# A change to a kernel

A Trainium2 kernel in Tile. Each change is traced through the code before it is run; then its result is given, and at the end why.

## The inputs

From the reference program:

~~~python
D_MODEL = 2048
BATCH = 1
SEQ = 512
DEPTH = 1
N_HEADS = 8
N_KV_HEADS = 2
HEAD_DIM = 128
ATTN_WIDTH = N_HEADS * HEAD_DIM
KV_WIDTH = N_KV_HEADS * HEAD_DIM
Q_BLOCK = 128
ROPE_THETA = 10000.0
ROPE_PAIRS = HEAD_DIM // 4
GRID_W = 64
LRU_WIDTH = D_MODEL // 2
LRU_BLOCKS = 8
LRU_BW = LRU_WIDTH // LRU_BLOCKS
LRU_C = 8.0
CONV_W = 4
CONV_PAD = (2, 1)
MIX_WIDTH = ATTN_WIDTH + LRU_WIDTH
IN_WIDTH = ATTN_WIDTH + 2 * KV_WIDTH + ATTN_WIDTH + 2 * LRU_WIDTH
SPLITS = (ATTN_WIDTH,
          ATTN_WIDTH + KV_WIDTH,
          ATTN_WIDTH + 2 * KV_WIDTH,
          2 * ATTN_WIDTH + 2 * KV_WIDTH,
          2 * ATTN_WIDTH + 2 * KV_WIDTH + LRU_WIDTH)
EPS = 1e-6
kernel_name = "hymba_griffin_axialrope_hybrid_block"
_drawn_inputs = setup_inputs
def setup_inputs(seed: int = 0) -> dict:
    key = jax.random.key(seed)
    ks = jax.random.split(key, 16)
    f32 = jnp.float32
    x = jax.random.normal(ks[0], (BATCH, SEQ, D_MODEL), f32)
    norm_w = 1.0 + 0.02 * jax.random.normal(ks[1], (D_MODEL,), f32)
    w_in = jax.random.normal(ks[2], (D_MODEL, IN_WIDTH), f32) * D_MODEL ** -0.5
    q_norm_w = 1.0 + 0.02 * jax.random.normal(ks[3], (HEAD_DIM,), f32)
    k_norm_w = 1.0 + 0.02 * jax.random.normal(ks[4], (HEAD_DIM,), f32)
    conv_w = jax.random.normal(ks[5], (CONV_W, 1, LRU_WIDTH), f32) * CONV_W ** -0.5
    conv_b = 0.01 * jax.random.normal(ks[6], (LRU_WIDTH,), f32)
    lru_wa = jax.random.normal(ks[7], (2, LRU_BLOCKS, LRU_BW, LRU_BW), f32) * LRU_BW ** -0.5
    lru_ba = 0.01 * jax.random.normal(ks[8], (2, LRU_WIDTH), f32)
    lru_wx = jax.random.normal(ks[9], (2, LRU_BLOCKS, LRU_BW, LRU_BW), f32) * LRU_BW ** -0.5
    lru_bx = 0.01 * jax.random.normal(ks[10], (2, LRU_WIDTH), f32)
    u = jax.random.uniform(ks[11], (2, LRU_WIDTH), f32, minval=0.9, maxval=0.999)
    a0 = u ** (1.0 / LRU_C)
    lru_lambda = jnp.log(a0) - jnp.log1p(-a0)
    attn_norm_w = 1.0 + 0.02 * jax.random.normal(ks[12], (ATTN_WIDTH,), f32)
    lru_norm_w = 1.0 + 0.02 * jax.random.normal(ks[13], (LRU_WIDTH,), f32)
    w_out = jax.random.normal(ks[14], (MIX_WIDTH, D_MODEL), f32) * MIX_WIDTH ** -0.5
    return {"x": x, "norm_w": norm_w, "w_in": w_in, "q_norm_w": q_norm_w, "k_norm_w": k_norm_w,
            "conv_w": conv_w, "conv_b": conv_b, "lru_wa": lru_wa, "lru_ba": lru_ba,
            "lru_wx": lru_wx, "lru_bx": lru_bx, "lru_lambda": lru_lambda,
            "attn_norm_w": attn_norm_w, "lru_norm_w": lru_norm_w, "w_out": w_out}
def setup_inputs(seed=0):
    import zlib
    import numpy as np
    out = dict(_drawn_inputs(seed))
    spreads = {}
    factors = {'norm_w': 3.044,
     'q_norm_w': 7.885,
     'k_norm_w': 7.817,
     'lru_ba': 54.462,
     'lru_bx': 42.226,
     'attn_norm_w': 31.492,
     'lru_norm_w': 29.702,
     'conv_b': 3.218}
    for name, (base, spread) in spreads.items():
        noise = np.random.default_rng([zlib.crc32(name.encode()), seed]).standard_normal(out[name].shape)
        drawn = base * np.exp(spread * noise) if base else spread * noise
        out[name] = __import__('jax').numpy.asarray(drawn.astype(out[name].dtype))
    for name, factor in factors.items():
        out[name] = (out[name] * factor).astype(out[name].dtype)
    return out
~~~

## The kernel

This version passes the check below. Parts that the changes do not touch are left out, as marked.

~~~python
import itertools
from contextlib import ExitStack
import numpy as np
import concourse.bass as bass
import concourse.tile as tile
from concourse import mybir
from concourse._compat import with_exitstack
from concourse.masks import make_identity
F32 = mybir.dt.float32
F32R = mybir.dt.float32r
AF = mybir.ActivationFunctionType
ALU = mybir.AluOpType
AX = mybir.AxisListType
P = 128
SEQ = 512
DM = 2048
KT = DM // P
NT = SEQ // P
HD = 128
NH = 8
NKV = 2
G = NH // NKV
NB = 8
EPS = 1e-6
GRID_W = 64
ROPE_PAIRS = HD // 4
ROPE_THETA = 10000.0
LRU_K2, LRU_B4 = 12, 9
AHEAD = 600
SOON = 150
WARM, WARM2 = 12, 5
BEGIN, STEPS, LATE = 11, 2, 3
H = 256
B = 32
TURNED = 2
NQ = P // B
C_Q, C_K, C_GA, C_XR, C_GL = 0, 1024, 1536, 2560, 3584
R_CW, R_CB, R_BA, R_BX, R_LAM, R_AN, R_LN, R_END = 0, 32, 40, 56, 72, 88, 96, 104
@with_exitstack
def hybrid_kernel(
    ctx: ExitStack,
    tc: tile.TileContext,
    x: bass.AP,
    norm_w: bass.AP,
    w_in: bass.AP,
    q_norm_w: bass.AP,
    k_norm_w: bass.AP,
    conv_w: bass.AP,
    conv_b: bass.AP,
    lru_wa: bass.AP,
    lru_ba: bass.AP,
    lru_wx: bass.AP,
    lru_bx: bass.AP,
    lru_lambda: bass.AP,
    attn_norm_w: bass.AP,
    lru_norm_w: bass.AP,
    w_out: bass.AP,
    rope: bass.AP,
    out: bass.AP,
):
    nc = tc.nc
    xf = x.rearrange("b s d -> (b s) d")
    of = out.rearrange("b s d -> (b s) d")
    pools, order = {}, {"left": [], "right": []}
    def opened(name, side):
        pools[name] = tc.alloc_tile_pool(name=name, bufs=1, side=side, reuse_waits="tile")
        order[side].append(name)
        return pools[name]
    def closed(*names):
        for name in names:
            for side in order.values():
                if side and side[-1] == name:
                    side.pop()
                    pools.pop(name).release()
    cp = opened("cp", "left")
    wring = opened("wr", "left").ring(3 * 4096, name="wring")
    opened("xw", "left")
    opened("pad", "right").tile([P, 8], F32, name="pad")
    hring = opened("hq", "right").ring(8 * 2048, name="hring")
    aring = pools["hq"].ring(8 * 2048, name="aring")
    opened("lru", "right")
    ps = ctx.enter_context(tc.tile_pool(name="ps", bufs=4, space=bass.MemoryType.PSUM))
    dram = ctx.enter_context(tc.tile_pool(name="dram", bufs=1, space=bass.MemoryType.DRAM))
    cnt = [0]
    def nm(s):
        cnt[0] += 1
        return f"{s}_{cnt[0]}"
    def x2():
        return pools["xw"].tile([P, SEQ], F32R, tag="x2", bufs=32, name=nm("x2"))
    def k2(dt=F32, shape=(P, SEQ)):
        return pools["lru"].tile(list(shape), dt, tag="k2", bufs=LRU_K2, name=nm("k2"))
    def b4(dt=F32, shape=(P, 2, SEQ)):
        return pools["lru"].tile(list(shape), dt, tag="b4", bufs=LRU_B4, name=nm("b4"))
    def at(tag, bufs, shape, dt=F32):
        return pools["att"].tile([P, *shape], dt, tag=tag, bufs=bufs, name=nm(tag))
    def ev(dt=F32):
        for pool, n in (("lru", 4), ("qkv", 4), ("fin", 4)):
            if pool in pools:
                return pools[pool].tile([P, SEQ], dt, tag="ev", bufs=n, name=nm("ev"))
    def pj():
        return ps.tile([P, SEQ], F32, tag="pj", name=nm("pj"))
    def mm():
        return ps.tile([P, SEQ], F32, tag="mm", name=nm("mm"))
    def const(shape, name, dt=F32):
        return cp.tile(list(shape), dt, tag=name, name=name)
    def f(ap):
        return ap.bitcast(F32)
    def mm3(acc, lh, ll, rh, rl, start, stop):
        nc.tensor.matmul(acc, lh, rh, start=start, stop=False)
        nc.tensor.matmul(acc, lh, rl, start=False, stop=False)
        nc.tensor.matmul(acc, ll, rh, start=False, stop=stop)
    ones = const([P, P], "ones")
    nc.vector.memset(ones, 1.0)
    s0 = ExitStack()
    s0.enter_context(tc.manual_schedule(engines={mybir.EngineType.Pool}))
    ident = const([P, P], "ident")
    make_identity(nc, ident)
    ones_r = const([P, P], "ones_r", F32R)
    nc.gpsimd.memset(f(ones_r), 1.0)
    nhalf = const([P, 48], "nhalf")
    nc.gpsimd.memset(nhalf, -0.5)
    both_ = const([P, P], "both")
    half = P // 2
    nc.gpsimd.tensor_add(both_[:, :half], ident[:, :half], ident[:, half:])
    nc.gpsimd.tensor_copy(both_[:, half:], both_[:, :half])
    s0.close()
    nw_st = const([KT, P], "nw_st")
    vec_st = const([R_END, P], "vec_st")
    def vec_load():
        for lo, src in (
            (R_CW, conv_w.rearrange("t o (n p) -> (t o n) p", p=P)),
            (R_CB, conv_b.rearrange("(n p) -> n p", p=P)),
            (R_BA, lru_ba.rearrange("d (n p) -> (d n) p", p=P)),
            (R_BX, lru_bx.rearrange("d (n p) -> (d n) p", p=P)),
            (R_LAM, lru_lambda.rearrange("d (n p) -> (d n) p", p=P)),
            (R_AN, attn_norm_w.rearrange("(n p) -> n p", p=P)),
            (R_LN, lru_norm_w.rearrange("(n p) -> n p", p=P)),
        ):
            nc.gpsimd.dma_start(vec_st[lo : lo + src.shape[0], :], src)
    nw = const([P, KT], "nw")
    vec = const([P, R_END], "vec")
    def columns(dst, src):
        n = src.shape[0]
        pt = mm()
        nc.tensor.transpose(pt[:, :n], src, ident[:n, :n])
        with tc.high_priority():
            nc.vector.tensor_copy(dst, pt[:, :n])
    def v1(r):
        return vec[:, r : r + 1]
    loads_done, held = {}, []
    def wraw(w, r0, c0, nk=1, queue=nc.sync):
        raw = wring.tile([P, 2, SEQ], F32, name=nm("wr"))
        src = w[r0 : r0 + 2 * P, c0 : c0 + SEQ].rearrange("(k p) e -> p k e", p=P)
        for k in range(nk):
            ks = slice(k * 2 // nk, (k + 1) * 2 // nk)
            with behind(held[:1]):
                loads_done[queue] = queue.dma_start(raw[:, ks, :], src[:, ks, :]).ins
            yield raw
    turn_of, split_done = [0], {}
    def wsplit(raw, k, copy=nc.scalar.copy):
        turn_of[0] += k
        pool = pools["wx" if "wx" in pools and turn_of[0] % 2 else "xw"]
        hi = pool.tile([P, SEQ], F32R, tag="wh", bufs=4, name=nm("wh"))
        lo = pool.tile([P, SEQ], F32R, tag="wl", bufs=4, name=nm("wl"))
        with behind(held[1:]):
            done = (
                copy(hi, raw[:, k, :]).ins,
                nc.vector.tensor_sub(lo, raw[:, k, :], f(hi)).ins,
            )
        split_done[-1] = split_done[turn_of[0] - k] = done
        return hi, lo
    def wload(w, r0, c0):
        with tc.high_priority(AHEAD):
            (raw,) = wraw(w, r0, c0)
            return [wsplit(raw, k) for k in range(2)]
    xh, xl = [None] * KT, [None] * KT
    ssq = const([P, NT, KT // 2], "ssq")
    def xload(c, nk=1):
        xc = b4(shape=(P, NT, 2 * P))
        for k in range(nk):
            ks = slice(k * 2 * P // nk, (k + 1) * 2 * P // nk)
            cs = slice(c * 2 * P + ks.start, c * 2 * P + ks.stop)
            nc.sync.dma_start(xc[:, :, ks], xf[:, cs].rearrange("(t p) d -> p t d", p=P))
            yield xc
    def behind(those):
        stack = ExitStack()
        for ins in those:
            stack.enter_context(tc.issue_after(ins))
        return stack
    def xturn(xc, kk, then=None):
        pt = mm()
        for t in range(NT):
            ks = slice(kk % 2 * P, (kk % 2 + 1) * P)
            nc.tensor.transpose(pt[:, t * P : (t + 1) * P], xc[:, t, ks], ident)
        if then:
            then()
        xh[kk], xl[kk] = x2(), x2()
        yield
        nc.scalar.activation(xh[kk], pt, AF.Identity, scale=nw[:, kk : kk + 1])
        yield
        nc.vector.scalar_tensor_tensor(
            xl[kk], pt, nw[:, kk : kk + 1], f(xh[kk]), op0=ALU.mult, op1=ALU.subtract
        )
        yield
    def xsquare(xc, c):
        for t in range(NT):
            if c >= TURNED:
                nc.scalar.activation(
                    xc[:, t, :], xc[:, t, :], AF.Square, accum_out=ssq[:, t, c : c + 1]
                )
            else:
                nc.vector.scalar_tensor_tensor(
                    xc[:, t, :], xc[:, t, :], 1.0, xc[:, t, :], op0=ALU.mult, op1=ALU.mult,
                    accum_out=ssq[:, t, c : c + 1],
                )
            if t % 2:
                yield
    def blocks(u, t, src):
        nc.vector.transpose(
            u[:, :, :, t, :].rearrange("p b k r -> p k b r"),
            src.rearrange("p (k b c) -> p k b c", k=2, c=B),
        )
    def put_aside(u, tag, bufs):
        aside_ = dram.tile([P, NQ, 2 * SEQ // NQ], F32, name=nm(tag), tag=tag, bufs=bufs)
        nc.sync.dma_start(aside_, u.rearrange("p b k t r -> p b (k t r)"))
        return aside_
    def put_apart(u, tag, bufs):
        aside_ = dram.tile([NQ, B, NQ, 2 * SEQ // NQ], F32, name=nm(tag), tag=tag, bufs=bufs)
        for i in range(NQ):
            nc.sync.dma_start(
                aside_[:, :, i].rearrange("b c x -> c b x"),
                u[i * B : (i + 1) * B].rearrange("p b k t r -> p b (k t r)"),
            )
        return aside_
    def bring_whole(to, aside_):
        return nc.sync.dma_start(
            to.rearrange("p i k t r -> p (i k t r)"), aside_.rearrange("b c i x -> (b c) (i x)")
        ).ins
    def bring_back(to, aside_):
        src = aside_.rearrange("(i c) b x -> b c i x", c=B)
        for b in range(NQ):
            nc.sync.dma_start(
                to[b * B : (b + 1) * B].rearrange("p i k t r -> p i (k t r)"), src[b]
            )
    def in_order(v):
        return v.rearrange("p (t i r) -> p i t r", t=NT, i=NQ)
    chunk, squares, halves, units, reads = {}, {}, {}, {}, []
    def load_x(c):
        (chunk[c],) = xload(c)
        squares[c] = xsquare(chunk[c], c)
    def turn_x(c):
        halves[c] = [xturn(chunk[c], 2 * c + k) for k in range(2)]
        step_x(c)
    def step_x(c):
        for half in halves[c]:
            next(half)
    def square_x(c):
        drain(squares[c])
    def block_x(c):
        units[c] = [ring.tile([P, NQ, 2, NT, B], F32, name=nm("xu")) for ring in (aring, hring)]
        for t in range(NT):
            blocks(units[c][0], t, chunk[c][:, t, :])
    def aside_x(c):
        units[c][0] = put_apart(units[c][0], "xd", KT // 2 - TURNED)
    def back_x(c):
        reads.append(bring_whole(units[c][1], units[c][0]))
    def whole_x(c):
        for k in range(2):
            v = units[c][1][:, :, k]
            nc.scalar.activation(v, v, AF.Identity, scale=nw[:, 2 * c + k : 2 * c + k + 1])
        for k in range(2):
            kk = 2 * c + k
            xh[kk], xl[kk] = x2(), x2()
            hi, lo = (in_order(v) for v in (xh[kk], xl[kk]))
            v = units[c][1][:, :, k]
            nc.scalar.copy(hi, v)
            nc.vector.tensor_sub(lo, v, f(hi))
    last_pool, laid = [None], [None]
    def rsqrt_mean(dst, src, n, width):
        nc.gpsimd.tensor_scalar(dst, src, 1.0 / n, EPS, op0=ALU.mult, op1=ALU.add)
        last_pool[0] = nc.gpsimd.tensor_tensor(dst, dst, nhalf[:, :width], op=ALU.pow).ins
    rstd = const([P, NT], "rstd")
    rbc = const([P, SEQ], "rbc")
    def rows(dst, col, dg):
        shape = [P, NT, 2, P // 2]
        two = const([P, NT, 4], "two", F32R)[:, :, :2]
        for n in range(2):
            own, other = (slice(m * P // 2, (m + 1) * P // 2) for m in (n, 1 - n))
            nc.vector.tensor_copy(two[own, :, n], col[own])
            nc.vector.tensor_sub(two[other, :, n], col[own], f(two[own, :, n]))
        d = dg()
        laid[0] = nc.vector.tensor_mul(
            d.rearrange("p t (h q) -> p t h q", h=2),
            both_.rearrange("p (h q) -> p h q", h=2)[:, None].broadcast_to(shape),
            f(two)[:, :, :, None].broadcast_to(shape),
        ).ins
        yield
        pb = pj()
        nc.tensor.matmul(pb, ones_r, d.rearrange("p t q -> p (t q)"), start=True, stop=True)
        nc.vector.tensor_copy(dst, pb)
        yield
    def xstats():
        s = const([P, NT], "xsum")
        nc.vector.reduce_sum(s, ssq, axis=AX.X)
        rsqrt_mean(rstd, s, DM, NT)
        yield
        yield from rows(rbc, rstd, lambda: k2(F32R, (P, NT, P)))
    def proj_feat(c0, acc, first=None, given={}, take=None, bank=pj):
        acc += [bank() for _ in range(4)]
        for c in range(KT // 2):
            if c < 2 and first:
                for k, (wh, wl) in enumerate(given.get(c, first)):
                    for j, (w, x_) in enumerate(((wh, xh), (wl, xh), (wh, xl))):
                        for e in range(4):
                            nc.tensor.matmul(
                                acc[e], w[:, e * P : (e + 1) * P], x_[2 * c + k],
                                start=c == k == j == 0, stop=False,
                            )
                            if (j, e) in ((1, 1), (2, 3)):
                                yield c, 2 * k + j - 1
                        if c == k == j == 0:
                            yield None
                continue
            if take:
                ws = take()
            else:
                ws = given[c] if c in given else wload(w_in, c * 2 * P, c0)
            for e in range(4):
                es = slice(e * P, (e + 1) * P)
                for k, (wh, wl) in enumerate(ws):
                    kk = 2 * c + k
                    mm3(acc[e], wh[:, es], wl[:, es], xh[kk], xl[kk], kk == 0, kk == KT - 1)
                yield c, e
    def tok_block(acc, w, r0, c0, lh, ll, nk):
        acc += [pj() for _ in range(NT)]
        for c in range(nk // 2):
            ws = wload(w, r0 + c * 2 * P, c0)
            for t in range(NT):
                ts_ = slice(t * P, (t + 1) * P)
                for k, (wh, wl) in enumerate(ws):
                    kk = 2 * c + k
                    mm3(acc[t], lh[kk][:, ts_], ll[kk][:, ts_], wh, wl, kk == 0, kk == nk - 1)
                yield c, t
    def proj_tok(c0, acc):
        yield from tok_block(acc, w_in, 0, c0, xh, xl, KT)
    def weave(fill, chain):
        for n in chain:
            for _ in range(n):
                next(fill, None)
    def drain(fill):
        for _ in fill:
            pass
    c1 = const([P, 2 * NB], "c1")
    c2 = const([P, 2 * NB], "c2")
    def lru_consts():
        lam = vec[:, R_LAM : R_LAM + 2 * NB]
        w = 2 * NB
        a, y, s, s2, acc = (const([P, w], f"lc{j}") for j in range(5))
        nc.vector.tensor_scalar(a, lam, -1.0, None, op0=ALU.mult)
        nc.vector.tensor_tensor(a, a, lam, op=ALU.max)
        nc.scalar.activation(y, a, AF.Exp, scale=-1.0)
        nc.vector.tensor_scalar(s, y, 2.0, None, op0=ALU.add)
        nc.vector.reciprocal(s, s)
        nc.vector.tensor_mul(s, s, y)
        nc.vector.tensor_mul(s2, s, s)
        nc.vector.tensor_scalar(acc, s2, 1.0 / 17, 1.0 / 15, op0=ALU.mult, op1=ALU.add)
        for j in (13, 11, 9, 7, 5, 3, 1):
            yield
            nc.vector.tensor_mul(acc, acc, s2)
            nc.vector.tensor_scalar(acc, acc, 1.0 / j, None, op0=ALU.add)
        nc.vector.tensor_mul(acc, acc, s)
        nc.vector.tensor_scalar(a, lam, -1.0, 0.0, op0=ALU.mult, op1=ALU.max)
# ... lines 373 to 378 left out
    def evac_bc(acc, first=()):
        res = []
        with tc.high_priority():
            for n, a in enumerate(acc):
                e = ev()
                with behind(first if n else ()):
                    nc.vector.tensor_mul(e, a, rbc)
                res.append(e)
        return res
# ... lines 388 to 404 left out
    def lru_pair(n0, xrs, grs, steps, rest, bank):
# ... lines 406 to 455 left out
        for b, n in enumerate((n0, n0 + 1)):
# ... lines 457 to 464 left out
            if b == 0:
                hp[n // 2] = hring.tile([P, 2, SEQ], F32, name=nm("hs"))
            nc.vector.tensor_add(hp[n // 2][:, b, :], i[:, 0, :], i[:, 1, :])
    def lru_squares():
        hsum = pools["rot"].tile([P, 2, SEQ], F32, tag="hsum", name="hsum")
        nc.scalar.activation(hsum, hp[0], AF.Square)
        for pair in hp[1:]:
            yield 2
            sq = pools["rot"].tile([P, 2, SEQ], F32, tag="hsq", bufs=1, name=nm("hsq"))
            nc.scalar.activation(sq, pair, AF.Square)
            nc.vector.tensor_add(hsum, hsum, sq)
        sums["l"] = hsum[:, 0, :]
        nc.gpsimd.tensor_add(sums["l"], sums["l"], hsum[:, 1, :])
    def rope_consts():
        rq, rk = (pools["rope"].tile([P, NT, 2, HD], F32, name=n, tag=n) for n in ("rq", "rk"))
# ... lines 480 to 493 left out
    def evac_tok(acc, tile_of):
        res = []
        with tc.high_priority():
            for t in range(NT):
                e = tile_of()
                nc.scalar.activation(e, acc[t], AF.Identity, scale=rstd[:, t : t + 1])
                res.append(e)
        return res
    def norm_rope(es, nh, tab):
        es = [e[:, : nh * HD].rearrange("p (h d) -> p h d", d=HD) for e in es]
        rs = []
        for e in es:
            r = pools["rot"].tile([P, nh], F32, tag=f"rr{nh}", bufs=NT, name=nm("rr"))
            for h in range(nh):
                sq = pools["rot"].tile([P, HD], F32, tag="sh", bufs=1, name=nm("sh"))
# ... lines 509 to 511 left out
        for t, (e, r) in enumerate(zip(es, rs)):
            sq = pools["rot"].tile([P, nh, HD], F32, tag="sq", bufs=2, name=nm("sq"))
# ... lines 514 to 528 left out
    def sent(es, nh, *us):
        us = us or [
            pools["rot"].tile([P, NQ, 2, NT, B], F32, tag="uq", bufs=2, name=nm("uq"))
            for _ in range(nh // 2)
        ]
        for n, u in enumerate(us):
            for t, e in enumerate(es):
                blocks(u, t, e[:, 2 * n : 2 * n + 2].rearrange("p h d -> p (h d)"))
            yield
            asides.append(put_aside(u, "qd", 5))
    def landed(aside_):
        to = pools["qkv"].tile([P, NQ, 2, NT, B], F32, tag="lq", bufs=2, name=nm("lq"))
        bring_back(to, aside_)
        return to
    def split_head(pair, k, hi, lo):
        src = pair[:, :, k]
        hi, lo = (in_order(v) for v in (hi, lo))
        return nc.scalar.copy(hi, src).ins, nc.vector.tensor_sub(lo, src, f(hi)).ins
    def kv(es):
# ... lines 548 to 550 left out
        for t in range(NT):
            vv = es[t][:, NKV * HD :]
            vt = pools["qkv"].tile([P, 2, NKV * HD], F32R, tag="v", bufs=NT, name=nm("v"))
# ... lines 554 to 561 left out
        for h in range(NKV):
            yield (12, 4)[h]
            kt = pools["qkv"].tile([P, 2, SEQ], F32R, tag="kt", bufs=NKV, name=nm("kt"))
            kth[h], ktl[h] = kt[:, 0, :], kt[:, 1, :]
            those = split_head(pair, h, kth[h], ktl[h])
        parts = halved(
            sums["l"],
            lambda: pools["rope"].tile([P, SEQ], F32R, tag="kv", bufs=NT, name=nm("kv")),
# ... lines 570 to 574 left out
    def turned(h):
        q = at("q", 2, (2, SEQ), F32R)
        qs[h] = q[:, 0, :], q[:, 1, :]
        split_head(pairs[h // 2], h % 2, *qs[h])
    pts, summed = {}, []
    def weights(q, g, t, turned_, first=()):
# ... lines 581 to 593 left out
        nc.vector.transpose(
            turned_[:, :, :, t % 2, :].rearrange("p a s c -> p s a c"),
            p.rearrange("p (s a c) -> p s a c", a=NQ, c=B),
        )
    def moved(turned_, half, his):
        aside_ = dram.tile([P, NQ, NT * H // NQ], F32, name=nm("pd"), tag="pd", bufs=2 * NH)
        nc.sync.dma_start(aside_, turned_.rearrange("p a s t c -> p a (s t c)"))
        yield
        if half == 0:
            his += [at(n, 1, (NT, 2, NQ, H // NQ), F32R) for n in ("ph", "pl")]
        pt = at("pt", 2, (NQ, NT, H // NQ))
        src = aside_.rearrange("(i r) a x -> a r i x", r=B)
        for a in range(NQ):
            nc.sync.dma_start(
                pt[a * B : (a + 1) * B].rearrange("p i s x -> p i (s x)"), src[a]
# ... lines 609 to 612 left out
    def values(h, hi, lo):
# ... lines 614 to 621 left out
        if h % 2 == 0:
            ap_[h // 2] = aring.tile([P, 2, SEQ], F32, name=nm("av"))
        av, asum = ap_[h // 2][:, h % 2, :], sums["a"]
        nc.vector.tensor_copy(
            av.rearrange("p (k t i c) -> p k i t c", k=2, i=NQ, c=B),
            o.rearrange("p (k i t c) -> p k i t c", k=2, i=NQ, c=B),
        )
        if h == 0:
# ... lines 630 to 635 left out
    def next_pair():
        pairs.append(landed(asides.pop(0)))
    def attention():
# ... lines 639 to 644 left out
        for i in range(last + NT + LATE):
            h, t = divmod(i, NT)
            if i < last:
                if t % 2 == 0:
                    u = at("u", 4, (NQ, NT, 2, B))
                first = pts[h - 2][2 + 2 * t : 4 + 2 * t] if h > 1 and t < 2 else ()
                weights(qs[h], h // G, t, u, first)
# ... lines 652 to 658 left out
            if i < 2:
                es = [e[:, 2 * i : 2 * i + 2] for e in rot]
                writes.append(sent(es, 2, at("u", 4, (NQ, 2, NT, B))))
                next(writes[i])
            elif i < 4:
# ... lines 664 to 685 left out
    def fin_s(shape=(P, SEQ), dt=F32):
        return pools["fin"].tile(list(shape), dt, tag="s", bufs=2, name=nm("s"))
    eps = const([P, 48], "eps")
    nc.gpsimd.memset(eps, EPS)
    def halved(src, tile_of, those=()):
        both = tile_of()
        low, high = src[: P // 2], src[P // 2 :]
        nc.vector.tensor_add(low, low, high)
        with behind(those):
            nc.scalar.copy(both[: P // 2], low)
            nc.vector.tensor_sub(both[P // 2 :], low, f(both[: P // 2]))
        return both
    def spread(dst, both, n, those=()):
        pb = mm()
        nc.tensor.matmul(pb, ones_r, both, start=True, stop=True)
        nc.scalar.activation(dst, pb, AF.Sqrt, scale=1.0 / n, bias=eps[:, :1])
        for t in range(NT):
            ts_ = slice(t * P, (t + 1) * P)
            with behind(those):
                nc.vector.reciprocal(dst[:, ts_], dst[:, ts_])
    gbc = const([P, SEQ], "gbc")
    def normed(pair):
        nc.vector.tensor_mul(pair, pair, gbc[:, None, :].broadcast_to([P, 2, SEQ]))
    P1, Q6, Q5, Q7, P2, Q3, Q4 = 0, 5, 4, 3, 2, 6, 1
    NP = DM // (2 * P)
    tokens = [slice(t * P, (t + 1) * P) for t in range(NT)]
    def seven(pair, hi, lo):
        src = pair.rearrange("p k (j e) -> p (k j) e", e=H)
        res = pools["fin"].tile([P, 4, H], F32, tag="t4", bufs=2, name=nm("t4"))
        a = nc.vector.tensor_sub
        a(res[:, 0:2], src[:, 0:1].broadcast_to([P, 2, H]), src[:, 1:3])
        a(res[:, 2], src[:, 1], res[:, 1])
        a(res[:, 3], src[:, 3], res[:, 2])
        for to, part in ((slice(0, 3), src[:, 1:4]), (slice(3, 7), res)):
            nc.scalar.copy(hi[:, to], part)
            nc.vector.tensor_sub(lo[:, to], part, f(hi[:, to]))
    def kept(pool, i):
        return [
            pools[pool].tile([P, 7, H], F32R, tag=f"{t}{i}", bufs=1, name=nm(t))
            for t in ("mh", "ml")
        ]
    split_of = [0]
    def split(*blocks):
        i = split_of[0] % 4
        split_of[0] += 1
        hi, lo = (
            pools["out" if i else "fin"].tile([P, 2, SEQ], F32R, tag=f"{t}{i}", bufs=1, name=nm(t))
# ... lines 733 to 741 left out
    t1, t2, t4, t30, t31 = (
        dram.tile([NP, P, SEQ + 16], F32, name=t, tag=t)[:, :, :SEQ]
# ... lines 744 to 746 left out
    def block(m, k, c, n=1):
        return w_out[(2 * m + k) * P : (2 * m + k + 1) * P, c * SEQ : (c + n) * SEQ]
    def copy_to(*pairs):
        with tc.issue_after(loads_done[nc.sync]):
            for dst, src in pairs:
                nc.sync.dma_start(dst, src)
    def add_to(dst, src):
        nc.gpsimd.dma_start(dst, src, accum_op=ALU.add)
    def first_sums():
        for m in range(NP + 1):
            if m < NP:
                copy_to(*((t3[g][m], block(m, 0, 2 * g)) for g in range(2)))
            if m:
                for g in range(2):
                    add_to(t3[g][m - 1], block(m - 1, 1, 2 * g))
            yield
        for m in range(NP):
            copy_to((t1[m], block(m, 0, 0)), (t2[m], t30[m]))
            yield
    def more_sums():
        for to, c in ((t1, 1), (t2, 1)):
            for m in range(NP):
                with tc.issue_after(last_pool[0]):
                    add_to(to[m], block(m, 0, c))
                yield
    def last_sums():
        for m in range(NP):
            copy_to((t4[m], t2[m]))
            yield
        for m in range(NP):
            with tc.issue_after(last_pool[0]):
                add_to(t4[m], block(m, 1, 1))
            yield
    def in_wr(n=2):
        return wring.tile([P, n, SEQ], F32, name=nm("wr"))
    def in_av(n=2):
        return aring.tile([P, n, SEQ], F32, name=nm("wr"))
    def in_kept(tag):
        return lambda: pools["out"].tile([P, 2, SEQ], F32, tag=tag, bufs=1, name=nm("wr"))
    def in_fin(tag, bufs, n):
        return pools["fin"].tile([P, n, SEQ], F32, tag=tag, bufs=bufs, name=nm("wr"))
# ... lines 788 to 792 left out
    def keep(i):
        if i < 6:
            return in_fin("s", 2, 1) if i < 2 else in_fin("ev", 4, 1)
        if i == 6:
            own.append(in_fin("t4", 2, 2))
        return own[-1][:, i - 6 : i - 5]
# ... lines 799 to 839 left out
    def outputs(work):
# ... lines 841 to 845 left out
        def feed(u):
            if u < len(feeds):
                next(feeds[u])
        def product(dst, i, k, b, n, ss=range(2), es=slice(None), ends_=(0, NP - 1)):
            ah, al = (t[:, k] for t in mixed[i][1])
            bh, bl = (t[:, n] for t in b)
            for s in ss:
                ts_ = slice(s * P, (s + 1) * P)
                for j, (lh, rh) in enumerate(((ah, bh), (ah, bl), (al, bh))):
                    nc.tensor.matmul(
                        dst[s][:, es], lh[:, ts_], rh[:, es],
                        start=i == ends_[0] and j == 0, stop=i == ends_[1] and j == 2,
                    )
        def banks(*kinds):
            return [[kind() for _ in range(2)] for kind in kinds]
        with tc.high_priority(SOON):
            for u in (0, 1, 0, 0, 1):
                feed(u)
        next(work)
        feed(1)
        next(work)
        feed(2)
        for g in range(2):
            xs = [
                pools["out"].tile([P, NT, SEQ], F32, tag=t, bufs=1, name=nm(t))
                for t in ("xt", "cb")
            ]
            def leave(t, j, queue, e0=0, e1=SEQ):
                c0 = (2 * g + j) * SEQ
                queue.dma_start(of[tokens[t], c0 + e0 : c0 + e1], xs[j][:, t, e0:e1])
            def last(t0, j, acc, ss=range(2), e0=0, e1=SEQ):
                for s in ss:
                    to = xs[j][:, t0 + s, e0:e1]
                    nc.vector.tensor_add(to, to, acc[s][:, e0:e1])
                    queue = nc.scalar if e1 < SEQ else nc.sync
                    leave(t0 + s, j, queue if g else nc.gpsimd, e0, e1)
            p1, q5, q6, q7 = banks(*((mm, mm, pj, pj), (pj, mm, mm, pj))[g])
            for i in range(NP):
                u = 16 * g + i
                xb, yb = parts[u]
                product(p1, i, P1, xb, 1)
                if i < NP - 1:
                    product(q5, i, Q5, xb, 0)
                    next(work, None)
                    feed(u + 2)
                    product(q6, i, Q6, yb, 0)
                    product(q7, i, Q7, yb, 1)
                    feed(u + 2)
                    feed(u + 3)
                    continue
                for s in range(2):
                    nc.scalar.copy(xs[1][:, 2 + s], p1[s])
                product(q6, i, Q6, yb, 0)
                for s in range(2):
                    nc.vector.tensor_sub(xs[1][:, s], xs[1][:, 2 + s], q6[s])
                product(q5, i, Q5, xb, 0)
                for s in range(2):
                    nc.vector.tensor_sub(xs[0][:, 2 + s], q5[s], xs[1][:, s])
                feed(u + 2)
                product(q7, i, Q7, yb, 1)
                for s in range(2):
                    nc.vector.tensor_add(xs[0][:, s], q7[s], xs[0][:, 2 + s])
                feed(u + 2)
                for s in range(2):
                    nc.vector.tensor_sub(xs[1][:, s], xs[1][:, s], q7[s])
                feed(u + 3)
            def residual(m, j):
                xr = in_av() if g else in_fin("t4", 2, 2)
                c0 = (2 * g + j) * SEQ
                nc.gpsimd.dma_start(
                    xr,
                    xf[2 * m * P : 2 * (m + 1) * P, c0 : c0 + SEQ].rearrange("(t p) e -> p t e", p=P),
                )
                yield
                to = xs[j][:, 2 * m : 2 * m + 2]
                nc.vector.tensor_add(to, to, xr)
                if (m, j) == (0, 0):
                    for t in range(2):
                        leave(t, 0, nc.gpsimd)
                yield
            rs = [residual(n // 2, n % 2) for n in range(4)]
            next(rs[0]), next(rs[1])
            q3, p2, q4 = banks(*((mm, mm, pj), (pj, mm, mm))[g])
            takes = ((q3, Q3, 0, 0), (p2, P2, 0, 1), (q4, Q4, 1, 0))
            ends = ((2, 0), (2, 1), (0, 1))
            added = (2, 3, 4, 5) if g else (2, 3, 5, 6)
            for i in range(NP - 2 * g):
                u = 16 * g + NP + i
                for (dst, k, b, n), (t0, j) in zip(takes, ends):
                    if g and i == NP - 3 and k == Q4:
                        product(dst, i, k, parts[u][b], n, (0,))
                        product(dst, i, k, parts[u][b], n, (1,), ends_=(0, i))
                        nc.vector.tensor_add(xs[j][:, t0 + 1], xs[j][:, t0 + 1], dst[1])
                    else:
                        product(dst, i, k, parts[u][b], n)
                    if i == NP - 1:
                        last(t0, j, dst)
                    if k == P2:
                        if g and i == 2:
                            next(rs[2]), next(rs[3])
                        if i in added:
                            next(rs[added.index(i)])
                        if not g and i in (2, 3):
                            next(rs[i])
                        feed(u + 2)
                feed(u + 2)
                feed(u + 3)
        for (dst, k, b, n), (t0, j) in zip(takes, ends):
            pieces = [(dst, (0, 1), 0, SEQ, (0, NP - 1))]
            if k == Q4:
                pieces = [(dst, (0,), 0, SEQ, (0, NP - 1))] + [
                    ((None, pj()), (1,), e0, e0 + H, (NP - 2, NP - 1)) for e0 in (0, H)
                ]
            for to, ss, e0, e1, ends_ in pieces:
                for i in (NP - 2, NP - 1):
                    product(to, i, k, parts[24 + i][b], n, ss, slice(e0, e1), ends_)
                last(t0, j, to, ss, e0, e1)
    ctx.enter_context(tc.manual_schedule(engines={mybir.EngineType.PE}))
    a1, a2, a3, a4, a5 = [], [], [], [], []
    warm, wv = mm(), nc.const_aps.tensor(1.0, [P, 2 * P], mybir.dt.bfloat16)
    def busy(n):
        for _ in range(n):
            nc.tensor.matmul(warm[:, : 2 * P], wv[:, :P], wv, start=True, stop=True)
    opened("rope", "left")
    busy(WARM)
    s1 = ExitStack()
    s1.enter_context(tc.manual_schedule(engines={mybir.EngineType.SP, mybir.EngineType.Pool}))
    s2 = ExitStack()
    s2.enter_context(
        tc.manual_schedule(engines={mybir.EngineType.Activation, mybir.EngineType.DVE})
    )
    given = {}
    with tc.high_priority():
        xs, ws = xload(0, 2), wraw(w_in, 0, C_XR, 2)
        nc.scalar.dma_start(nw_st, norm_w.rearrange("(k p) -> k p", p=P))
        xc, raw = next(xs), next(ws)
        next(xs), next(ws)
        table = const([P, 1], "table")
        nc.scalar.activation(table, ones[:, :1], AF.Exp)
        first = []
        def split_first():
            first.append(wsplit(raw, 0, nc.vector.tensor_copy))
        columns(nw, nw_st)
        drain(xturn(xc, 0, split_first))
        busy(WARM2)
    squares[0] = xsquare(xc, 0)
    stats, lrc = xstats(), lru_consts()
    raws, next_given = {}, {}
    def fetch_x(c):
        (raws[c],) = wraw(w_in, c * 2 * P, C_XR)
    def half_x(c, k):
        given.setdefault(c, []).append(wsplit(raws[c], k))
    def split_x(c):
        for k in range(2):
            half_x(c, k)
    def fetch_next(c):
        (raws[KT + c],) = wraw(w_in, c * 2 * P, C_XR + SEQ)
    def split_next(c):
        next_given[c] = [wsplit(raws[KT + c], k) for k in range(2)]
    def vectors(_):
        nc.vector.memset(vec_st[:1, :1], 0.0)
        vec_load()
    acts = {
        "L": load_x, "W": fetch_x, "T": turn_x, "H": step_x, "Q": square_x, "S": split_x,
        "B": block_x, "D": aside_x, "R": back_x, "V": whole_x, "Z": lambda _: next(stats),
        "M": lambda c: half_x(c, 0), "N": lambda c: half_x(c, 1),
        "J": lambda c: next(halves[c][0]), "K": lambda c: next(halves[c][1]),
        "C": lambda n: drain(itertools.islice(lrc, n)), "F": fetch_next, "P": split_next, "G": vectors,
    }
    moves = {
        None: "G0 Q0 L1 W1 M1 L2 F0 L3",
        (0, 2): "T1 H1 B2 J1 N1 K1 L4 D2 F1 W2 R2",
        (1, 0): "P0 B3 D3 B4",
        (0, 0, 1): "L5 Q3 P1 C5 D4 R3",
        (1, 0, 1): "V2 S2 Q2 W3 R4 L6 Q1 B5 D5",
        (2, 0): "V3 S3 W4 L7 B6 R5 D6 W5",
        (3, 0): "V4 Q4 S4 Q5 B7 W6 W7 R6 D7",
        (4, 0): "V5 S5 Q6 R7",
        (5, 0): "V6 S6 Q7 C3 Z0",
        (6, 0): "V7 S7 Z0",
    }
    def move(step):
        with tc.high_priority(AHEAD):
            for name in moves.get(step, "").split():
                acts[name[0]](int(name[1]))
    fill = proj_feat(C_XR + SEQ, a2, given=next_given, bank=mm)
    done = []
    for step in proj_feat(C_XR, a1, first, given):
        if step is None:
            with tc.high_priority():
                first.append(wsplit(raw, 1, nc.vector.tensor_copy))
                drain(xturn(xc, 1))
            move(None)
            continue
        move(step)
        if step == (1, 3):
            columns(vec, vec_st)
            for c, e in itertools.islice(fill, 8):
                move((c, e, 1))
        if step == (6, 0):
            s2.close()
        if step == (KT // 2 - 1, 0):
            with tc.high_priority():
                done.append(ev())
                nc.scalar.copy(done[0], a1[0])
        if step == (KT // 2 - 1, 2):
            with tc.high_priority():
                next(stats)
                scaled = nc.vector.tensor_mul(done[0], done[0], rbc).ins
    s1.close()
    s0.close()
    held.extend((reads[-1], laid[0]))
    last_x = loads_done["lru"] = reads[-1]
    wsums = itertools.chain(first_sums(), more_sums())
    def with_sums(fill, n, first=0, end=999):
        for k, _ in enumerate(fill):
            if first <= k < end and (k - first) % n == 0:
                next(wsums, None)
            yield
    fill = with_sums(fill, 8, 8)
    next(fill)
    held[1] = scaled
    weave(fill, lru_half(0, a1, done))
    drain(fill)
    rq, rk = rope_consts()
    kvs = []
    def kv_proj():
        yield from proj_tok(C_K, a3)
        kvs.extend(
            evac_tok(
                a3, lambda: pools["rope"].tile([P, SEQ], F32, tag="kv", bufs=NT, name=nm("kv"))
            )
        )
    weave(with_sums(kv_proj(), 8), lru_half(1, a2))
    closed("lru")
    opened("rot", "left")
    opened("qkv", "right")
    def q_proj(c0, acc):
        yield from proj_tok(c0, acc)
        rot[:] = norm_rope(evac_tok(acc, ev), G, rq)
    def both():
        yield from q_proj(C_Q, a4)
        drain(sent(rot, G))
        yield from q_proj(C_Q + SEQ, a5)
    fill = with_sums(both(), 3)
    weave(fill, kv(kvs))
    drain(fill)
    closed("rot", "rope", "wx")
    sums["a"] = const([P, SEQ], "asum")
    opened("att", "right")
    for shape, tag, bufs in (
        ([P, SEQ], "p", 3),
        ([P, 2, SEQ], "q", 2),
        ([P, NQ, NT, 2, B], "u", 4),
        ([P, NT, 2, NQ, H // NQ], "ph", 1),
        ([P, NT, 2, NQ, H // NQ], "pl", 1),
        ([P, NQ, NT, H // NQ], "pt", 2),
        ([P, 32], "pad", 1),
    ):
        pools["att"].tile(shape, F32, tag=tag, bufs=bufs, name=nm(tag))
    late = []
    chunks_ = iter(
        [(c * 2 * P, c0) for c0 in (C_GL, C_GL + SEQ, C_GA, C_GA + SEQ) for c in range(KT // 2)]
    )
    fetched = []
    def fetch():
        for at_ in itertools.islice(chunks_, 1):
            fetched.append(wload(w_in, *at_))
    def take():
        fetch()
        return fetched.pop(0)
    def gates():
        todo = iter(())
        for n, (c0, row) in enumerate(((C_GL, R_LN), (C_GL + SEQ, R_LN + 4), (C_GA, R_AN))):
            acc, wait = [], 0
            for k, _ in enumerate(proj_feat(c0, acc, take=take)):
                if n == 0 and k >= 16 and k % 4 == 0:
                    normed(hp[k // 4 - 4])
                if wait == 0:
                    wait = next(todo, 99)
                wait -= 1
                yield
            evacs = evac_bc(acc, summed)
            if n < 2:
                todo = gate(evacs, hp[2 * n : 2 * n + 2], row, None)
            else:
                late.extend(evacs)
    for _ in range(3):
        fetch()
    for _ in range(2):
        next_pair()
    fill = with_sums(gates(), 2)
    with tc.manual_schedule(engines={mybir.EngineType.SP}):
        weave(fill, attention())
    closed("att", "qkv")
    opened("fin", "right")
    for shape, tag, bufs in (
        [([P, 2, SEQ], t + "0", 1) for t in ("wh", "wl")]
        + [([P, SEQ], "s", 2), ([P, SEQ], "ev", 4)]
        + [([P, 7, H], f"{t}{i}", 1) for i in (3, 2, 1, 0) for t in ("mh", "ml")]
        + [([P, 4, H], "t4", 2)]
    ):
        pools["fin"].tile(shape, F32, tag=tag, bufs=bufs, name=nm(tag))
    mixed = [[(NH + 2 * q) * P, None] for q in range(4)] + [[2 * q * P, None] for q in range(4)]
    def build(i, pair, parts):
        mixed[i][1] = parts
        seven(pair, *parts)
    for q in range(4):
        build(q, hp[q], kept("fin", q))
    drain(fill)
    def later():
        with tc.high_priority():
            parts = halved(sums["a"], lambda: fin_s(dt=F32R))
        yield 2
        with tc.high_priority():
            spread(gbc, parts, NH * HD, split_done[turn_of[0] - 2][1:])
        yield 4
        for pair in ap_[:2]:
            normed(pair)
        yield 4
        todo = gate(late, ap_[:2], R_AN, fin_s)
        for _ in range(3):
            yield next(todo)
        build(4, ap_[0], [hring.tile([P, 7, H], F32R, name=nm(t)) for t in ("mh", "ml")])
        yield from todo
        for pair in ap_[2:]:
            normed(pair)
    acc = []
    wsums = last_sums()
    fill = with_sums(proj_feat(C_GA + SEQ, acc, take=take), 1, 8, 8 + 2 * NP)
    weave(fill, later())
    drain(fill)
    closed("xw")
    opened("out", "left")
    for shape, tag in (
        [([P, NT, SEQ], t) for t in ("xt", "cb")]
        + [([P, 7, H], f"{t}{i}") for i in (5, 7, 6) for t in ("ml", "mh")]
        + [([P, 2, SEQ], f"{t}{i}") for i in (3, 2, 1) for t in ("wl", "wh")]
    ):
        pools["out"].tile(shape, F32, tag=tag, bufs=1, name=nm(tag))
    def last_gates():
        gs = evac_bc(acc)
        yield
        drain(gate(gs, ap_[2:], R_AN + 4, fin_s))
        yield
        yield
        build(5, ap_[1], kept("out", 5))
        yield
        yield
        build(6, ap_[2], kept("out", 6))
        yield
        build(7, ap_[3], kept("out", 7))
        yield
    last = ExitStack()
    E = mybir.EngineType
    last.enter_context(tc.manual_schedule(engines={E.Activation, E.DVE, E.SP, E.Pool}))
    outputs(last_gates())
    last.close()
    closed("out", "wr", "cp")
    closed("fin", "hq", "pad")
def _rope_table():
    s = np.arange(SEQ)
    row = (s // GRID_W).astype(np.float32)
    col = (s % GRID_W).astype(np.float32)
    ex = -np.arange(ROPE_PAIRS, dtype=np.float32) / np.float32(ROPE_PAIRS)
    inv = np.power(np.float32(ROPE_THETA), ex).astype(np.float32)
    ar, ac = row[:, None] * inv[None, :], col[:, None] * inv[None, :]
    cos = [np.cos(ar), np.cos(ar), np.cos(ac), np.cos(ac)]
    sin = [-np.sin(ar), np.sin(ar), -np.sin(ac), np.sin(ac)]
    return np.stack([np.concatenate(cos, 1), np.concatenate(sin, 1)], 1).astype(np.float32)
_INS = [
# ... lines 1217 to 1219 left out
def kernel(**inputs):
# ... lines 1221 to 1225 left out
    for name, a in given + [("rope", _rope_table())]:
        arrays[f"in_{name}_dram"] = a
        args.append(
            nc.dram_tensor(
# ... lines 1230 to 1232 left out
    args.append(nc.dram_tensor("out_0_dram", (1, SEQ, DM), F32, kind="ExternalOutput").ap())
# ... lines 1234 to 1238 left out
~~~

## The check

Each version is built for the chip and then run in the instruction-level simulator with its race detector on. The run must end, and the outputs must be finite and agree with the reference within bounds. A version can fail by a data race, a semaphore race, a deadlock, NaN or inf, wrong values, a read of memory that it has not written, or a refusal by the build. The simulator fills memory that was never written with NaN and refuses most reads of bytes that still belong to an earlier tile. Tile gives a tile its slot at its first write; tiles of one tag take their slots in the order in which the code first writes them, while other ready work may be reordered; a deadlock over slots is found when the kernel is built. The race detector takes semaphore waits and drains, with what follows from them, as order. Queue order serves between TensorE's matmuls and transposes, except in the row-tile case below; on another engine it does not order a compute instruction's write after an earlier compute instruction's read, whatever the distance. It also counts as data races, when nothing orders them, two engines on one PSUM bank and 32-partition quadrant, reads included; two matmuls from different row tiles of one tiling mode into one bank and quadrant; and two Pool instructions in which different Q7 cores both read or both write the same 16 partitions, the cores being counted from each operand's start partition. A wait on an engine's compute instruction covers its earlier compute instructions. Most reads of SBUF or PSUM bytes last written under another tensor's name are refused, padding included.

## Change 1, to the kernel above

~~~diff
--- before.py
+++ after.py
@@ -32,7 +32,7 @@
 BEGIN, STEPS, LATE = 11, 2, 3
 H = 256
 B = 32
-TURNED = 2
+TURNED = 3
 NQ = P // B
 C_Q, C_K, C_GA, C_XR, C_GL = 0, 1024, 1536, 2560, 3584
 R_CW, R_CB, R_BA, R_BX, R_LAM, R_AN, R_LN, R_END = 0, 32, 40, 56, 72, 88, 96, 104
@@ -204,7 +204,7 @@
         yield
     def xsquare(xc, c):
         for t in range(NT):
-            if c >= TURNED:
+            if c >= 2:
                 nc.scalar.activation(
                     xc[:, t, :], xc[:, t, :], AF.Square, accum_out=ssq[:, t, c : c + 1]
                 )
@@ -1013,16 +1013,16 @@
         "C": lambda n: drain(itertools.islice(lrc, n)), "F": fetch_next, "P": split_next, "G": vectors,
     }
     moves = {
-        None: "G0 Q0 L1 W1 M1 L2 F0 L3",
-        (0, 2): "T1 H1 B2 J1 N1 K1 L4 D2 F1 W2 R2",
-        (1, 0): "P0 B3 D3 B4",
-        (0, 0, 1): "L5 Q3 P1 C5 D4 R3",
-        (1, 0, 1): "V2 S2 Q2 W3 R4 L6 Q1 B5 D5",
-        (2, 0): "V3 S3 W4 L7 B6 R5 D6 W5",
-        (3, 0): "V4 Q4 S4 Q5 B7 W6 W7 R6 D7",
-        (4, 0): "V5 S5 Q6 R7",
-        (5, 0): "V6 S6 Q7 C3 Z0",
-        (6, 0): "V7 S7 Z0",
+        None: "G0 Q0 L1 W1 M1 L2 F0 F1",
+        (0, 2): "T1 N1 H1 J1 L3 K1 W2 L5",
+        (1, 0): "P0 Q1 B3",
+        (1, 3): "T2 P1 L4 D3 H2 H2 Q2 L7 L6 B5 R3 B4",
+        (1, 0, 1): "S2 B7 D4 W3 Q5 B6 D5 V3 R4",
+        (2, 0): "S3 W4 R5 Q3 D6 C3 W5 V4 D7 R6",
+        (3, 0): "S4 V5 W6",
+        (4, 0): "S5 Q7 C5 V6 R7",
+        (5, 0): "S6 W7 Q4 V7",
+        (6, 0): "S7 Q6 Z0 Z0",
     }
     def move(step):
         with tc.high_priority(AHEAD):
@@ -1037,9 +1037,10 @@
                 drain(xturn(xc, 1))
             move(None)
             continue
+        if step == (1, 3):
+            columns(vec, vec_st)
         move(step)
         if step == (1, 3):
-            columns(vec, vec_st)
             for c, e in itertools.islice(fill, 8):
                 move((c, e, 1))
         if step == (6, 0):
~~~

### Trace

1. The diff, hunk by hunk.
- `TURNED = 3`: its one remaining printed use is `put_apart(units[c][0], "xd", KT // 2 - TURNED)`, so the `bufs` of the DRAM tag "xd" goes from 6 to 5.
- `if c >= 2`: this is the old value written out; chunks 0 and 1 are squared on VectorE, the rest on ScalarE.
- `moves`: chunk 2 takes "T2 H2 H2" in place of "B2 D2 R2 V2". This touches PSUM tag "mm" (4 slots), `aring`, `hring`, tags "b4", "x2", "wh", "wl", `wring`, and the generators `lrc` and `stats`.
- `columns(vec, vec_st)` moves above `move(step)` at (1, 3). It takes one "mm" tile.

2. Order of steps. For c < 2, `proj_feat` yields `c, 2 * k + j - 1` at (j, e) = (1, 1) and (2, 3), which gives (c,0), (c,1) for k = 0 and (c,2), (c,3) for k = 1. The sequence is None, (0,0)..(0,3), (1,0)..(1,3). Then come eight steps of `fill`, with keys (0,0,1)..(0,3,1), (1,0,1)..(1,3,1). After those, (2,0) is yielded after the e = 0 matmuls of c = 2. Chunk c therefore needs `xh[2c]`, `xh[2c+1]` and `given[c]` before step (c,0).

3. Is each chunk ready in time?
- Chunk 1: "T1" allocates, "H1" does both activations, "J1" and "K1" both subtractions. "M1" and "N1" give both weight halves by (0,2).
- Chunk 2: "L2" is at None. At (1,3), "T2" runs each `xturn` to its first `yield`, and two "H2" write `xh[4]`, `xh[5]`, then `xl[4]`, `xl[5]`. "W2" is at (0,2) and "S2" at (1,0,1), before the c = 2 matmuls.
- Chunk 3: L (0,2), B (1,0), D and R (1,3), V (1,0,1), W (1,0,1), S (2,0).
- Chunk 4: L, B (1,3); D, R (1,0,1); W, V (2,0); S (3,0).
- Chunk 5: L (0,2); B (1,3); D (1,0,1); R, W (2,0); V (3,0); S (4,0).
- Chunk 6: L (1,3); B (1,0,1); D, W, R (2,0); V (4,0); S (5,0).
- Chunk 7: L (1,3); B (1,0,1); D (2,0); R (4,0); W, V (5,0); S (6,0).
Every chain runs L, B, D, R, V and W, S in order and ends before its chunk is multiplied. "F0 F1" precede "P0" (1,0) and "P1" (1,3), both ahead of `fill`.

4. Does an in-place square precede a read of its chunk? `xsquare` overwrites `xc`. Q0 follows `drain(xturn(xc, 1))`. Q1 follows T1, Q2 follows T2. Q5 at (1,0,1) follows B5; Q3 (2,0), Q7 (4,0), Q4 (5,0) and Q6 (6,0) follow their B. The new pair is the TensorE read of `chunk[2]` against the ScalarE write in Q2; both name the same tile, traced read first, and Tile sets the wait for that. All eight columns of `ssq` are written before the first "Z0", which runs `reduce_sum`. The second "Z0" reaches the `yield` inside `rows`, and `next(stats)` at (7,2) is the third advance, as before.

5. `lrc`. "C3" then "C5" is eight advances, as "C5" then "C3" was. The first reads `vec` at (2,0), after `columns(vec, vec_st)` writes it. The tail of `lru_consts` is left out.

6. Small tags. "xd" takes five tiles (chunks 3 to 7) with `bufs` 5. "b4" takes eight chunks in 9 slots. "x2" takes 32 tiles in 32 slots. `aring` and `hring` each lose one unit of 4·2·4·32 = 1024 words.

7. "mm" slots, counted in trace order: `warm` 1, `columns(nw)` 2, `xturn` kk 0 and 1 as 3 and 4, T1 as 5 and 6, `columns(vec)` 7, T2 as 8 and 9, `a2` as 10 to 13. Can `a2` hold a slot that T2 needs? The TensorE order is manual, and T2's transposes are traced before `fill` starts, so 8 and 9 are written first. `a2` needs all four slots, so it waits for the release of 6 to 9. Tile 7 is read by `tensor_copy(dst, pt[:, :n])`, and 8 and 9 by the two "H2" steps. With the move first, 7 would only change places; no count exceeds 4.

8. Do the readers of 7 to 9 depend on `a2`? ScalarE and VectorE run in traced order under `s2`.
- VectorE at (1,3): `vec` copy, P1 subtractions, then the `scalar_tensor_tensor` for kk 4 and 5.
- ScalarE: P1 copies, then the activations for kk 4 and 5.
P1 stands ahead of those readers, so the question is whether P1 gets its "wh" and "wl" slots without `fill`.

9. "wh" slots. `turn_of[0] += k` and `pools["wx" if "wx" in pools and turn_of[0] % 2 else "xw"]` choose the pool. No printed line opens "wx"; beside the line just quoted, only `closed("rot", "rope", "wx")` names it. No `opened("wx", ...)` stands in the printed main sequence before this loop, so the count is made with all tiles in "xw", 4 slots, which is also the tighter case.
- Tiles 1, 2: `first`, read by the c = 0 matmuls.
- Tiles 3, 4: M1, N1, read by the c = 1 matmuls.
- Tiles 5, 6: P0 at (1,0), freed by c = 0, already issued.
- Tiles 7, 8: P1 at (1,3). They need 3 and 4. Step (1,3) is yielded after (j, e) = (2, 3) of k = 1, the last c = 1 matmul, so both are fully read ahead of T2 on TensorE.
P1 does not need `fill`, so the chain P1, H2, `a2` has no cycle. The old table put P1 at (0,0,1), in the same slots.

10. S2 at (1,0,1), tiles 9 and 10, needs 5 and 6, read by `fill` c = 0, which is complete. S3 at (2,0), tiles 11 and 12, needs 7 and 8, read by `fill` c = 1, also issued. S(c+1) at (c,0) needs the pair of c−1. S7 at (6,0) needs chunk 5's pair. Each is behind on TensorE.

11. `wring` is sized 3·4096: twelve raws of 1024 words if counted in words, three if in bytes. The SP queue is in traced order, so the byte case is tested. Fetches: W0, W1, F0, F1, W2, W3, W4, W5, W6, W7.
- F1 at None needs W0 free: both splits of `first` precede it.
- W2 at (0,2) needs W1 free: "N1" comes earlier in that move.
- W3 needs F0, split by P0. W4 needs F1, split by P1. W5 needs W2, split by S2. W6 needs W3, split by S3. W7 needs W4, split by S4.
Every release is traced before the fetch that needs it.

12. `aring` and `hring` in bytes: 16384 holds four units. `aring` units are first written at B3, B5, B4, B7, B6. The fifth, B6, needs unit 3, released by D3 at (1,3). `hring` units are allocated in order 3, 5, 4, 7, 6 but written in order R3, R4, R5, R6, R7. R4 writes the third-allocated unit before the second. R6 writes the fifth while 3 (V3 at (1,0,1)) and 4 are done. Space suffices either way. The old table allocated and wrote in one order; how a ring treats the swapped order, the Trainium skill does not say, and this is left open.

13. PSUM conflicts on T2's tiles. The activation and the `scalar_tensor_tensor` read one bank, which the Trainium skill page "PSUM — Partial Sum Buffer" counts as a collision if they overlap. The second reads `f(xh[kk])`, written by the first, so it waits. `held` takes `reads[-1]`, still R7.

14. Weighing. No data dependency is broken and no slot cycle appears in "mm", "wh", "wl", "xd" or `wring`. The riskiest new access is `a2` taking "mm" slots behind H2, which stands behind P1; the yield at `(j, e) in ((1, 1), (2, 3))` closes it. The remaining risk is a build-time deadlock or refusal from the ring order in step 12. The forecast is a pass.

Verdict before the run: it passes the check (chance of passing: 66 in 100).

### Result

The version deadlocked.

~~~text
DeadlockException: Deadlock detected!
Tile ml_952_4550 (needed by I-4556, InstTensorTensor from kernel.py::721) is waiting for a slot of tag 'hring_72_10' of pool 'hq' (bufs=1); live tiles on the bytes of that tag's free slots: mh_951_4549.
Tile wr_1006_4744 (needed by I-4747, InstDMACopy from kernel.py::808) is waiting for a slot of tag 'aring_73_9' of pool 'hq' (bufs=1); live tiles on the bytes of that tag's free slots: av_640_3149.
If tiles on the same bytes must be live at the same time, give one of them other bytes, for example with offset= or a larger ring window.
  line 1235, in kernel: with tile.TileContext(nc) as tc:
~~~

## Trying a fix

`hring` holds 16384 bytes: ml_952 waits on live mh_951 there. Before the change six 4096-byte "xu" and four "hs" tiles left the ring at 8192; "mh" (7168 bytes) took 8192-15360 and "ml" wrapped to 0-7168. With `TURNED = 3` and chunk 2's "B2", "R2" gone, five and four leave it at 4096: "mh" takes 4096-11264, "ml" wraps to 0-7168 and overlaps it, yet `seven` needs both. I-4556, blocked, still reads `ap_[0]` (likely av_640), so wr_1006 in `aring` waits behind it. A repair has to separate the pair. Passing over one unit in each ring does so and also restores `aring`'s old positions, on which left-out users of `in_av` may rest; joining "mh" and "ml" would leave those shifted.

~~~diff
--- before.py
+++ after.py
@@ -246,4 +246,6 @@
         return v.rearrange("p (t i r) -> p i t r", t=NT, i=NQ)
     chunk, squares, halves, units, reads = {}, {}, {}, {}, []
+    for ring in (hring, aring):
+        ring.tile([P, 2, SEQ], F32, name=nm("skip"))
     def load_x(c):
         (chunk[c],) = xload(c)
~~~

Six units precede the "hs" and "av" tiles again, so "mh" starts at 8192 and "ml" at 0, without overlap, and I-4556 can release av_640. The five "xu" tiles start at unit 1; the fifth shares a unit with chunk 3, released earlier by D3 or V3. The new risk is a ring tile that is never written; the kernel already makes such tiles in "pad" and "att". A race hidden by the deadlock remains possible, but a pass is likelier. Chance of passing: 83 in 100.

The patched version passed the check.

The run confirms that one passed-over unit per ring ends the overlap and the stall behind it, though the version was not run on a chip. The patch cures the fault and keeps the whole change. It does not show that `aring` needed its tile; that rested on a guess at left-out users of `in_av`. The layout stays tied to the count of ring tiles; the `hring.tile` pair in `build(4, ...)` is the other place to mend.

## Why change 1 failed

The message gives the rule that tiles that must be live together need different bytes, and it reports "mh" and "ml" on the same bytes. That a tile drawn from a ring lies where the tiles before it leave the position, counted in bytes and with a wrap, is read from the code and the refused pair, and it fits the passing run. Before the change, the count of six units protected the line in `build(4, ...)`; nothing in that line did.

On a chip. The build stops while the instructions are being ordered, so no program exists and nothing reaches a chip.

The trace in hindsight. Step 6 recorded "`aring` and `hring` each lose one unit" and drew nothing from it. Step 12 counted only the "xu" units and wrote "Space suffices either way". It assumed that fewer tiles cannot hurt a ring, and no step visited the later users of the rings. The printed `hring.tile` calls for "hs" and for the `[P, 7, H]` pair were enough to find the fault.

The risk kept open in steps 12 and 14, units allocated as 3, 5, 4, 7, 6 and written in another order, was not the fault: the patched version keeps that order. Step 14 was therefore wrong to name it as the remaining risk.

Step 3 has a slip: "W6" is at (3,0), not (2,0). It still precedes "S6" at (5,0), so nothing follows from it.

To carry over. When a change adds, removes or resizes a tile drawn from a ring, carry the ring's position in bytes through every later tile of that ring. Check above all tiles whose size does not divide the ring and that must be live together.
